# A change to a kernel

A Trainium2 kernel in Tile. Each change is traced through the code before it is run; then its result is given, and at the end why.

## The inputs

From the reference program:

~~~python
D_MODEL = 2048
BATCH = 1
SEQ = 512
DEPTH = 2
DEC_BATCH = 8
DEC_SEQ = 16
PAST_LEN = 512
CHUNK = 64
Q_BLOCK = 128
N_MIXERS = 2
N_SB_LAYERS = (DEPTH + 1) // 2
N_GLA_LAYERS = DEPTH // 2
SB_HEADS = 16
SB_HEAD_DIM = D_MODEL // SB_HEADS
SB_WIDTH = SB_HEADS * SB_HEAD_DIM
GLA_HEADS = 4
GLA_DK = (D_MODEL // 2) // GLA_HEADS
GLA_DV = D_MODEL // GLA_HEADS
GLA_GATE_RANK = 16
GLA_TAU = 16.0
GLA_IN = 2 * GLA_HEADS * GLA_DK + 2 * GLA_HEADS * GLA_DV + GLA_GATE_RANK
EPS = 1e-6
kernel_name = "sb_gla_hybrid_stream_step"
_drawn_inputs = setup_inputs
def setup_inputs(seed: int = 0) -> dict:
    key = jax.random.key(seed)
    ks = jax.random.split(key, 18)
    nrm = lambda k, shape, s: jax.random.normal(k, shape, jnp.float32) * s
    D = D_MODEL
    return {
        "x_prompt": nrm(ks[0], (BATCH, SEQ, D), 1.0),
        "x_sample": nrm(ks[1], (DEC_BATCH, DEC_SEQ, D), 1.0),
        "cache_sb_k": nrm(ks[2], (N_SB_LAYERS, DEC_BATCH, PAST_LEN, SB_HEADS, SB_HEAD_DIM), 1.0),
        "cache_sb_v": nrm(ks[3], (N_SB_LAYERS, DEC_BATCH, PAST_LEN, SB_HEADS, SB_HEAD_DIM), 1.0),
        "state_gla": nrm(ks[4], (N_GLA_LAYERS, DEC_BATCH, GLA_HEADS, GLA_DK, GLA_DV), 1.0),
        "c_prompt": nrm(ks[5], (BATCH, D), 1.0),
        "c_sample": nrm(ks[6], (DEC_BATCH, D), 1.0),
        "w_ada": nrm(ks[7], (DEPTH, D, 3 * D), 0.5 * D ** -0.5),
        "b_ada": nrm(ks[8], (DEPTH, 3 * D), 0.01),
        "norm_g": 1.0 + nrm(ks[9], (DEPTH, D), 0.01),
        "sb_w_in": nrm(ks[10], (N_SB_LAYERS, D, 4 * SB_WIDTH), D ** -0.5),
        "sb_w_out": nrm(ks[11], (N_SB_LAYERS, SB_WIDTH, D), SB_WIDTH ** -0.5),
        "gla_w_in": nrm(ks[12], (N_GLA_LAYERS, D, GLA_IN), D ** -0.5),
        "gla_w_a2": nrm(ks[13], (N_GLA_LAYERS, GLA_GATE_RANK, GLA_HEADS * GLA_DK), GLA_GATE_RANK ** -0.5),
        "gla_b_a": nrm(ks[14], (N_GLA_LAYERS, GLA_HEADS * GLA_DK), 0.1),
        "gla_norm_g": 1.0 + nrm(ks[15], (N_GLA_LAYERS, GLA_HEADS * GLA_DV), 0.01),
        "gla_w_out": nrm(ks[16], (N_GLA_LAYERS, GLA_HEADS * GLA_DV, D), (GLA_HEADS * GLA_DV) ** -0.5),
        "final_norm_g": 1.0 + nrm(ks[17], (D,), 0.01),
    }
def setup_inputs(seed=0):
    import zlib
    import numpy as np
    out = dict(_drawn_inputs(seed))
    spreads = {}
    factors = {'norm_g': 4.673, 'gla_norm_g': 51.159, 'final_norm_g': 31.798, 'gla_b_a': 3.318}
    for name, (base, spread) in spreads.items():
        noise = np.random.default_rng([zlib.crc32(name.encode()), seed]).standard_normal(out[name].shape)
        drawn = base * np.exp(spread * noise) if base else spread * noise
        out[name] = __import__('jax').numpy.asarray(drawn.astype(out[name].dtype))
    for name, factor in factors.items():
        out[name] = (out[name] * factor).astype(out[name].dtype)
    return out
~~~

## The kernel

This version passes the check below. Parts that the changes do not touch are left out, as marked.

~~~python
from contextlib import ExitStack
import concourse.bass as bass
import concourse.tile as tile
from concourse import mybir
from concourse.masks import make_identity
from concourse._compat import with_exitstack
F32 = mybir.dt.float32
F32R = mybir.dt.float32r
U32 = mybir.dt.uint32
BF16 = mybir.dt.bfloat16
AF = mybir.ActivationFunctionType
ALU = mybir.AluOpType
P = 128
D = 2048
KT = D // P
NP = 512
NB = 8
NT = 16
T = NP + NB * NT
NSEQ = NB + 1
HALF = T // 2
PAST = 512
HEADS = 16
GH = 4
NK = 1024
EPS = 1e-6
NEG = -1.0e30
ZSCALE = 128 ** -0.5
TOK = T // P
WR = 4
NKEEP = 5
@with_exitstack
def hybrid_step_kernel(ctx: ExitStack, tc: tile.TileContext, A: dict, O: list):
    nc = tc.nc
    PS = bass.MemoryType.PSUM
    y_p, y_s, kp_o, vp_o, ks_o, vs_o, sp_o, ss_o = O
    mm = nc.tensor.matmul
    act = nc.scalar.activation
    dve = nc.vector
    def load(out, in_):
        nc.sync.dma_start(out=out, in_=in_)
    def store(out, in_):
        nc.sync.dma_start(out=out, in_=in_)
    cp = ctx.enter_context(tc.tile_pool(name="cp", bufs=1))
    hp = ctx.enter_context(tc.tile_pool(name="hp", bufs=1))
    wp = ctx.enter_context(tc.tile_pool(name="wp", bufs=3))
    ps = ctx.enter_context(tc.tile_pool(name="ps", bufs=1, space=PS))
    dp = ctx.enter_context(tc.tile_pool(name="dp", bufs=1, space=bass.MemoryType.DRAM))
    def bank(tag):
        bufs = {"mm": 5, "z": 1, "tp": 2}[tag]
        return ps.tile([P, 512], F32, tag=tag, name=f"ps_{tag}", bufs=bufs)
    ident = cp.tile([P, P], F32, name="ident")
    make_identity(nc, ident)
    mask_p = cp.tile([P, P], F32, name="mask_p")
    nc.gpsimd.memset(mask_p, 0.0)
    nc.gpsimd.affine_select(out=mask_p, in_=mask_p, pattern=[[-1, P]], base=0,
                            channel_multiplier=1, compare_op=ALU.is_gt, fill=NEG)
    mask_n = cp.tile([P, 32], F32, name="mask_n")
# ... lines 59 to 69 left out
    zero_c = cp.tile([P, 1], F32, name="zero_c")
    nc.gpsimd.memset(zero_c, 0.0)
    mhalf = cp.tile([P, TOK], F32, name="mhalf")
    nc.gpsimd.memset(mhalf, -0.5)
    crow = cp.tile([120, P], F32, name="crow")
    load(crow[0:32, :], A["norm_g"].rearrange("l (k d) -> (l k) d", d=P))
    load(crow[32:48, :], A["gla_norm_g"].rearrange("l (k d) -> (l k) d", d=P))
    load(crow[48:56, :], A["gla_b_a"].rearrange("l (k d) -> (l k) d", d=P))
    load(crow[56:120, :], A["b_ada"][:, :2 * D].rearrange("l (k d) -> l k d", d=P))
    cols = cp.tile([P, 120], F32, name="cols")
    sh_t = [cp.tile([P, KT, NSEQ], F32, name=f"sh{i}") for i in range(2)]
    sc_t = [cp.tile([P, KT, NSEQ], F32, name=f"sc{i}") for i in range(2)]
    gate_d = [dp.tile([NSEQ, D], F32, name=f"gate{i}") for i in range(2)]
    hs = [slice(0, HALF), slice(HALF, T)]
    st_d = {n: [[dp.tile([P, w], F32, name=f"{n}_{h}_{d}") for d in range(2)] for h in range(GH)]
            for n, w in (("k", 256), ("v", 512))}
    x1_d = [dp.tile([P, D], F32, name=f"x1_{a}") for a in range(TOK)]
    og_d = [[dp.tile([P, T], F32, name=f"og{l}_{k}") for k in range(KT)] for l in range(2)]
    def wpiece(src, a, n, pool=wp, bufs=2):
        r = wp.tile([P, 1024], F32, tag="wr", name="wr", bufs=WR)[:, :a * n]
        h, lo = (pool.tile([P, 1024], F32R, tag=t, name=t, bufs=bufs)[:, :a * n] for t in ("wh", "wl"))
        load(r.rearrange("p (a n) -> p a n", a=a), src)
        nc.scalar.copy(h, r)
        dve.tensor_tensor(lo, r, h.bitcast(F32), op=ALU.subtract)
        v = "p (a n) -> p a n"
        return h.rearrange(v, a=a), lo.rearrange(v, a=a)
    def ada_mod(pool, wpool, wtag, wbufs, i, k0, n):
        w, each = 64 * n, 4 // n
        acc = bank("mm")
        src = A["w_ada"][i].rearrange("(p kt) (t n) -> p kt t n", kt=KT, t=3)
        for kt in range(0, KT, each):
            r = wpool.tile([P, 1024], F32, tag=wtag, name=wtag, bufs=wbufs)
            for e in range(each):
                load(r[:, 4 * w * e:4 * w * e + 4 * w].rearrange("p (t n) -> p t n", t=2),
                     src[:, kt + e, 0:2, P * k0:P * k0 + 2 * w])
            r4 = r.rearrange("p (e q c) -> p e q c", e=each, q=4)
            for e in range(each):
                for q in range(4):
                    mm(acc[32 * q:32 * q + 32, :w], cT[:, kt + e, :], r4[:, e, q, :],
                       start=kt + e == 0, stop=kt + e == KT - 1)
            if kt + each < KT:
                yield
        row = pool.tile([P, 256], F32, tag="ada_r", name="ada_r", bufs=2)[:, :w]
        dve.tensor_copy(row, acc[:, :w])
        tp = bank("tp")
        ns = n // 2
        for s in range(ns):
            nc.tensor.transpose(tp[:, P * s:P * s + P], row[:, P * s:P * s + P], ident)
        v = tp[:, :P * ns].rearrange("p (s t h r) -> p t h s r", s=ns, t=2, h=2)
        for h in range(2):
            ks = slice(k0 + ns * h, k0 + ns * h + ns)
            def col(c0):
                return cols[:, c0 + ks.start:c0 + ks.stop].unsqueeze(2).to_broadcast([P, ns, NSEQ])
            sh, sc, b0 = sh_t[i][:, ks, :], sc_t[i][:, ks, :], 56 + 32 * i
            dve.tensor_tensor(sh, v[:, 0, h, :, :NSEQ], col(b0), op=ALU.add)
            dve.scalar_tensor_tensor(sc, v[:, 1, h, :, :NSEQ], 1.0, col(b0 + KT), op0=ALU.add, op1=ALU.add)
            dve.tensor_tensor(sc, sc, col(16 * i), op=ALU.mult)
        yield
    def ada_gate(pool, i):
        bias = pool.tile([P, 512], F32, tag="ada_bg", name="ada_bg")
# ... lines 130 to 134 left out
        for kt in range(KT):
            for hf in range(2):
                r = wp.tile([P, 1024], F32, tag="wr", name="wr", bufs=WR)
# ... lines 138 to 150 left out
    def rstd_of(pool, ss, n, name):
        w = ss.shape[1]
        ms = pool.tile([P, w], F32, tag=name + "_ms", name=name + "_ms")
        nc.gpsimd.tensor_scalar(ms, ss, 1.0 / n, EPS, op0=ALU.mult, op1=ALU.add)
        r = pool.tile([P, w], F32, tag=name + "_r", name=name + "_r")
        nc.gpsimd.tensor_tensor(r, ms, mhalf[:, :w], op=ALU.pow)
        return r
    def rstd_row(pool, ss, bc, a):
        r = rstd_of(pool, ss, D, "nrm")
        wide = pool.tile([P, P], F32, tag="rstd_w", name="rstd_w", bufs=2)
        dve.tensor_copy(wide, r.to_broadcast([P, P]))
        tp = bank("tp")
        mm(tp[:, :P], wide, ident, start=True, stop=True)
        nc.scalar.copy(bc[:, P * a:P * a + P], tp[:, :P])
    def modulate(pool, i, kt, xT, bc):
        h = hp.tile([P, T], F32R, tag=f"hh{kt}", name=f"hh{kt}")
        t = pool.tile([P, T], F32, tag="mod", name="mod", bufs=3)
# ... lines 168 to 174 left out
        lo = hp.tile([P, T], F32R, tag=f"hl{kt}", name=f"hl{kt}")
        act(h[:, :NP], t[:, :NP], AF.Identity, bias=b0)
        nc.scalar.copy(h[:, NP:], t[:, NP:])
        dve.scalar_tensor_tensor(lo[:, :NP], t[:, :NP], b0, h[:, :NP].bitcast(F32),
                                 op0=ALU.add, op1=ALU.subtract)
        dve.tensor_tensor(lo[:, NP:], t[:, NP:], h[:, NP:].bitcast(F32), op=ALU.subtract)
        return h, lo
    def x_src(a):
        if a < 4:
            return A["x_prompt"][0, P * a:P * a + P, :]
        return A["x_sample"].rearrange("b t d -> (b t) d")
    FULL = [(4 * n, 4) for n in range(4)]
    fill, rate = iter(()), 1
    def more():
        for _ in range(rate):
            next(fill, None)
    def ws_gemm(hT, w, n0, evac, segs=FULL):
        acc = [[bank("mm") for _ in hs] for _ in range(2)]
        src = w.rearrange("(kt p) n -> p kt n", p=P)
        k_first, k_last = segs[0][0], segs[-1][0] + segs[-1][1] - 1
        for k0, nk in segs:
            wh, wl = wpiece(src[:, k0:k0 + nk, n0:n0 + 256], nk, 256)
            for half in range(2):
                c = slice(P * half, P * half + P)
                for k4 in range(nk):
                    kt = k0 + k4
                    h, lo = hT[kt]
                    for l, r, last in ((wh, h, False), (wh, lo, False), (wl, h, True)):
                        for nt, s in enumerate(hs):
                            mm(acc[half][nt][:, :HALF], l[:, k4, c], r[:, s],
                               start=kt == k_first and l is wh and r is h,
                               stop=kt == k_last and last)
                if k0 == segs[-1][0]:
                    for nt in range(2):
                        evac(half, nt, acc[half][nt][:, :HALF])
            more()
    def hs_gemm256(hT, w, n0, evac, segs=FULL):
        acc = [bank("mm") for _ in range(3)]
        src = w.rearrange("(kt p) n -> p kt n", p=P)
        k_first, k_last = segs[0][0], segs[-1][0] + segs[-1][1] - 1
        for k0, nk in segs:
            wh, wl = wpiece(src[:, k0:k0 + nk, n0:n0 + 256], nk, 256)
            for g in range(3):
                for a in range(2 * g, min(2 * g + 2, TOK)):
                    o = acc[g][:, 256 * (a % 2):256 * (a % 2) + 256]
                    c = slice(P * a, P * a + P)
                    for k4 in range(nk):
                        kt = k0 + k4
                        h, lo = hT[kt]
                        for l, r, first, last in ((h, wh, True, False), (h, wl, False, False), (lo, wh, False, True)):
                            mm(o, l[:, c], r[:, k4, :], start=kt == k_first and first and a % 2 == 0,
                               stop=kt == k_last and last, skip_group_check=True)
                if k0 == segs[-1][0]:
                    for a in range(2 * g, min(2 * g + 2, TOK)):
                        evac(a, acc[g][:, 256 * (a % 2):256 * (a % 2) + 256])
            more()
    def hs_gemm512(hT, w, n0, evac, mid=None, toks=range(TOK), piece=wpiece):
        acc = {a: bank("mm") for a in toks}
        src = w.rearrange("(kt p) n -> p kt n", p=P)
        for pc in range(8):
            if pc == 2 and mid is not None:
                mid()
            for k2 in range(2):
                hT[2 * pc + k2]
            wh, wl = piece(src[:, 2 * pc:2 * pc + 2, n0:n0 + 512], 2, 512)
            for a in toks:
                c = slice(P * a, P * a + P)
                for k2 in range(2):
                    kt = 2 * pc + k2
                    h, lo = hT[kt]
                    for l, r, first, last in ((h, wh, True, False), (h, wl, False, False), (lo, wh, False, True)):
                        mm(acc[a], l[:, c], r[:, k2, :], start=kt == 0 and first, stop=kt == KT - 1 and last)
                if pc == 7:
                    evac(a, acc[a])
            more()
    class Branch(dict):
        def __init__(self, layer):
            self.layer, self.on_chip = layer, {}
        def __missing__(self, kt):
            r = self.on_chip.get(kt)
            if r is None:
                r = wp.tile([P, 1024], F32, tag="wr", name="og_in", bufs=WR)[:, :T]
                load(r, og_d[self.layer][kt])
            h = hp.tile([P, T], F32R, tag=f"hh{kt}", name=f"hh{kt}")
            lo = hp.tile([P, T], F32R, tag=f"hl{kt}", name=f"hl{kt}")
            nc.scalar.copy(h, r)
            dve.tensor_tensor(lo, r, h.bitcast(F32), op=ALU.subtract)
            self[kt] = h, lo
            return self[kt]
    def abreast(units, n):
        going = []
        while units or going:
            while units and len(going) < n:
                going.append(units.pop(0))
            going = [u for u in going if next(u, u) is not u]
    def gate_bc(pool, i, c):
        g = pool.tile([P, 2, 512], F32, tag="gate_bc", name="gate_bc", bufs=2)
        cs = slice(512 * c, 512 * c + 512)
        load(g[:, 0, :], gate_d[i][0, cs].partition_broadcast(P))
        for b in range(NB):
            load(g[NT * b:NT * b + NT, 1, :], gate_d[i][1 + b, cs].partition_broadcast(NT))
        return g
    l0 = ExitStack()
    ad = l0.enter_context(tc.tile_pool(name="ad", bufs=1, reuse_waits="tile"))
    qp = l0.enter_context(tc.tile_pool(name="qp", bufs=2, reuse_waits="tile"))
    cT = ad.tile([P, KT, 32], F32, name="cT")
    nc.gpsimd.memset(cT, 0.0)
    def put(dst, eng, part):
        def evac(half, nt, pt):
            o = dst[:, half, hs[nt]]
            if part:
                dve.tensor_tensor(o, pt, o, op=ALU.add)
            else:
                eng(o, pt)
        return evac
    def put_rows(dst, part):
        def evac(a, pt):
            if part:
                dve.tensor_tensor(dst[:, a, :], pt, dst[:, a, :], op=ALU.add)
            else:
                nc.scalar.copy(dst[:, a, :], pt)
        return evac
    def silu_times(o, z):
        sg = qp.tile([P, HALF], F32, tag="sg", name="sg")
        act(sg, z, AF.Sigmoid)
        dve.tensor_tensor(sg, z, sg, op=ALU.mult)
        dve.tensor_tensor(o, o, sg, op=ALU.mult)
    def put_silu(o):
        def evac(half, nt, pt):
            silu_times(o[:, half, hs[nt]], pt)
        return evac
    def head_tiles():
        q, k = (qp.tile([P, 2, T], F32, tag=n, name=n) for n in ("q", "k"))
        return q, k, qp.tile([P, TOK, 256], F32, tag="v", name="v")
    def project(t, p, segs, part, values=True):
        q, k, v = t
        w, n0, end = A["sb_w_in"][0], 256 * p, segs[-1] == FULL[-1]
        ws_gemm(h1, w, n0 + D, put(k, dve.tensor_copy, part), segs)
        ws_gemm(h1, w, n0, put(q, nc.scalar.copy, part), segs)
        if end:
            key_rows(k, n0)
        if values:
            project_values(v, p, segs, part)
    def project_values(v, p, segs, part):
        w, n0, end = A["sb_w_in"][0], 256 * p, segs[-1] == FULL[-1]
        hs_gemm256(h1, w, n0 + 2 * D, put_rows(v, part), segs)
        if end:
            store(vp_rows[:, n0:n0 + 256].rearrange("(a p) n -> p a n", p=P), v[:, :4, :])
            store(vs_rows[:, n0:n0 + 256], v[:, 4, :])
    kp_rows = kp_o.rearrange("l b t h d -> (l b t) (h d)")
    vp_rows = vp_o.rearrange("l b t h d -> (l b t) (h d)")
    ks_rows = ks_o.rearrange("l b t h d -> (l b t) (h d)")
    vs_rows = vs_o.rearrange("l b t h d -> (l b t) (h d)")
    def key_rows(k, n0):
        kr = qp.tile([P, TOK, 256], F32, tag="kr", name="kr", bufs=1)
        for g in range(3):
            tp = bank("tp")
            toks = range(2 * g, min(2 * g + 2, TOK))
            for a in toks:
                for hh in range(2):
                    c = 256 * (a % 2) + P * hh
                    nc.tensor.transpose(tp[:, c:c + P], k[:, hh, P * a:P * a + P], ident)
            dve.tensor_copy(kr[:, toks.start:toks.stop, :],
                            tp[:, :256 * len(toks)].rearrange("p (a n) -> p a n", n=256))
        store(kp_rows[:, n0:n0 + 256].rearrange("(a p) n -> p a n", p=P), kr[:, :4, :])
        store(ks_rows[:, n0:n0 + 256], kr[:, 4, :])
    h1 = []
    pairs = [head_tiles() for _ in range(2)]
    zg0 = qp.tile([P, 2, T], F32, tag="o", name="zg0")
    with tc.tile_pool(name="st", bufs=1, reuse_waits="tile") as st:
        c9 = st.tile([P, NSEQ, KT], F32, name="c9")
        load(c9[:, 0, :], A["c_prompt"][0].rearrange("(p kt) -> p kt", kt=KT))
        load(c9[:, 1:, :], A["c_sample"].rearrange("r (p kt) -> p r kt", kt=KT))
        dve.tensor_copy(cT[:, :, :NSEQ], c9.rearrange("p r kt -> p kt r"))
        tp = bank("tp")
        nc.tensor.transpose(tp[:, :120], crow, ident[:120, :120])
        dve.tensor_copy(cols, tp[:, :120])
        xT = [hp.tile([P, T], F32, tag=f"hl{kt}", name=f"xT{kt}") for kt in range(KT)]
        bc = st.tile([P, T], F32, name="rstd_bc")
        for a in range(TOK):
            ss2 = st.tile([P, 2], F32, tag="ss2", name="ss2", bufs=2)
            for hf in range(2):
                xr = st.tile([P, 1024], F32, tag="xr", name="xr", bufs=3)
                load(xr, x_src(a)[:, 1024 * hf:1024 * hf + 1024])
                junk = st.tile([P, 1024], BF16, tag="junk", name="junk", bufs=1)
                act(junk, xr, AF.Square, accum_out=ss2[:, hf:hf + 1])
                for k4 in range(2):
                    tp = bank("tp")
                    for s in range(4):
                        c = 512 * k4 + P * s
                        nc.tensor.transpose(tp[:, P * s:P * s + P], xr[:, c:c + P], ident)
                    for s in range(4):
                        e = nc.scalar.copy if s % 2 else dve.tensor_copy
                        e(xT[8 * hf + 4 * k4 + s][:, P * a:P * a + P], tp[:, P * s:P * s + P])
            ss = st.tile([P, 1], F32, tag="ss", name="ss", bufs=2)
            dve.tensor_tensor(ss, ss2[:, 0:1], ss2[:, 1:2], op=ALU.add)
            rstd_row(st, ss, bc, a)
        segs = [(0, 2), (2, 2)] + FULL[1:]
        for n, (k0, nk) in enumerate(segs + [(KT, 0)]):
            if nk:
                for _ in ada_mod(st, st, "ar", 3, 0, k0, nk):
                    pass
            if n:
                for p in range(2):
                    project(pairs[p], p, segs[n - 1:n], n > 1, p == 0)
                ws_gemm(h1, A["sb_w_in"][0], 3 * D, put(zg0, nc.scalar.copy, n > 1), segs[n - 1:n])
            for kt in range(k0, k0 + nk):
                h1.append(modulate(st, 0, kt, xT[kt], bc))
    def rest_of_ada():
        yield from ada_gate(ad, 0)
        for k0, nk in FULL:
            yield from ada_mod(ad, wp, "wr", WR, 1, k0, nk)
        yield from ada_gate(ad, 1)
    fill = rest_of_ada()
    og0, og1 = Branch(0), Branch(1)
    with tc.tile_pool(name="at", bufs=2, reuse_waits="tile") as at:
        zeros = zero_c.to_broadcast([P, 544])
        a_new = [at.tile([P, P], F32, name=f"a_new{m}", bufs=1) for m in range(4)]
        for m in range(4):
            nc.gpsimd.memset(a_new[m], 0.0)
        def stick(z, zn, n):
            w = n + (32 if zn is not None else 0)
            s1 = at.tile([P, 544], F32, tag="s1", name="s1")
            k1 = at.tile([P, 545], F32, tag="k1", name="k1")
            act(k1[:, :n], z, AF.Sigmoid, scale=-ZSCALE)
            act(s1[:, :n], z, AF.Sigmoid, scale=ZSCALE)
            if zn is not None:
                act(k1[:, n:w], zn, AF.Sigmoid, scale=-ZSCALE)
                act(s1[:, n:w], zn, AF.Sigmoid, scale=ZSCALE)
            nc.gpsimd.memset(k1[:, w:w + 1], 1.0)
            kr = k1[:, :w][:, ::-1]
            dve.tensor_tensor_scan(kr, kr, zeros[:, :w], 1.0, ALU.mult, ALU.add)
            return s1, k1
        def prompt_unit(hh, qb, q, k, v, out):
            n = P * (qb + 1)
            qs = slice(P * qb, P * qb + P)
            z = bank("z")
            mm(z[:, :n], q[:, hh, qs], k[:, hh, :n], start=True, stop=True)
            dve.tensor_tensor(z[:, qs], z[:, qs], mask_p, op=ALU.add)
            s1, k1 = stick(z[:, :n], None, n)
            dve.tensor_tensor(s1[:, :n], s1[:, :n], k1[:, 1:n + 1], op=ALU.mult)
            yield
            tp = bank("tp")
            for kb in range(qb + 1):
                c = slice(P * kb, P * kb + P)
                nc.tensor.transpose(tp[:, c], s1[:, c], ident)
            aT = at.tile([P, 5, P], F32, tag="aT", name="aT")
            nc.scalar.copy(aT[:, :qb + 1, :], tp[:, :n].rearrange("p (b t) -> p b t", t=P))
            yield
            o = bank("tp")
            for kb in range(qb + 1):
                mm(o[:, :P], v[:, kb, P * hh:P * hh + P], aT[:, kb, :], start=kb == 0, stop=kb == qb)
            nc.scalar.copy(out[:, hh, qs], o[:, :P])
        def sample_unit(p, m, q, k, v, out):
            tok = slice(NP + 32 * m, NP + 32 * m + 32)
            V, KTs = [], []
            for bi in range(2):
                b = 2 * m + bi
                kc = at.tile([P, 4, 256], F32, tag="kc", name="kc")
                vc = at.tile([P, 4, 256], F32, tag="vc", name="vc", bufs=3)
                for t, s in ((kc, "cache_sb_k"), (vc, "cache_sb_v")):
                    src = A[s][0, b].rearrange("(c p) h d -> p c (h d)", p=P)
                    load(t, src[:, :, 256 * p:256 * p + 256])
                V.append(vc)
                for hh in range(2):
                    tp = bank("tp")
                    for c in range(4):
                        nc.tensor.transpose(tp[:, P * c:P * c + P], kc[:, c, P * hh:P * hh + P], ident)
                    kt = at.tile([P, PAST], F32, tag="kt", name="kt", bufs=4)
                    (nc.scalar.copy if hh else dve.tensor_copy)(kt, tp)
                    KTs.append(kt)
                yield
            z, zn = bank("z"), bank("tp")
            for j in range(4):
                hh, bi = j // 2, j % 2
                mm(z[32 * j:32 * j + 32, :], q[:, hh, tok], KTs[2 * bi + hh], start=True, stop=True)
            for j in range(4):
                hh = j // 2
                mm(zn[32 * j:32 * j + 32, :32], q[:, hh, tok], k[:, hh, tok], start=True, stop=True)
            dve.tensor_tensor(zn[:, :32], zn[:, :32], mask_n, op=ALU.add)
            s1, k1 = stick(z, zn[:, :32], PAST)
            dve.tensor_tensor(s1[:, :PAST], s1[:, :PAST], k1[:, 1:PAST + 1], op=ALU.mult)
            an = a_new[m]
            dve.tensor_tensor(an[:, 32 * m:32 * m + 32], s1[:, PAST:PAST + 32], k1[:, PAST + 1:PAST + 33], op=ALU.mult)
            yield
            aT = at.tile([P, 5, P], F32, tag="aT", name="aT")
            tp = bank("tp")
            for c in range(4):
                nc.tensor.transpose(tp[:, P * c:P * c + P], s1[:, P * c:P * c + P], ident)
            nc.scalar.copy(aT[:, :4, :], tp.rearrange("p (b t) -> p b t", t=P))
            tp = bank("tp")
            nc.tensor.transpose(tp[:, :P], an, ident)
            dve.tensor_copy(aT[:, 4, :], tp[:, :P])
            yield
            o = bank("tp")
            for kb in range(5):
                for j in range(4):
                    hh, bi = j // 2, j % 2
                    hc = slice(P * hh, P * hh + P)
                    rhs = V[bi][:, kb, hc] if kb < 4 else v[:, 4, hc]
                    mm(o[32 * j:32 * j + 32, :P], aT[:, kb, 32 * j:32 * j + 32], rhs,
                       start=kb == 0, stop=kb == 4)
            osb = at.tile([P, P], F32, tag="osb", name="osb")
            dve.tensor_copy(osb, o[:, :P])
            tp = bank("tp")
            nc.tensor.transpose(tp[:, :P], osb, ident)
            for hh in range(2):
                zv = out[:, hh, tok].rearrange("p (b t) -> p b t", b=2)
                ov = tp[:, 64 * hh:64 * hh + 96].rearrange("p (b t) -> p b t", b=2)[:, :, :NT]
                dve.tensor_copy(zv, ov)
        def attention(p):
            q, k, v = pairs[p]
            o = qp.tile([P, 2, T], F32, tag="o", name="o")
            units = []
            for m in range(4):
                units.append(sample_unit(p, m, q, k, v, o))
                for n in (2 * m, 2 * m + 1):
                    units.append(prompt_unit(n // 4, n % 4, q, k, v, o))
            abreast(units, 4)
            return o
        def gate(p, o):
            if p:
                ws_gemm(h1, A["sb_w_in"][0], 256 * p + 3 * D, put_silu(o))
            else:
                for hh in range(2):
                    for s in hs:
                        silu_times(o[:, hh, s], zg0[:, hh, s])
            for hh in range(2):
                if p < LATE:
                    store(og_d[0][2 * p + hh], o[:, hh, :])
                else:
                    og0.on_chip[2 * p + hh] = o[:, hh, :]
        NPAIR = HEADS // 2
        LATE = NPAIR - 2
        outs = []
        for p in range(NPAIR):
            rate = 1 + p % 2
            outs.append(attention(p))
            if p == 0:
                project_values(pairs[1][2], 1, FULL, False)
            if 1 <= p < NPAIR - 1:
                pairs.append(head_tiles())
                project(pairs[p + 1], p + 1, FULL, False)
            if p < LATE:
                gate(p, outs[p])
        for p in range(LATE, NPAIR):
            gate(p, outs[p])
        for kt in og0.on_chip:
            og0[kt]
        for _ in fill:
            pass
    l0.close()
    wa = cp.tile([P, KT, 32], F32R, name="wa")
    wr = wp.tile([P, 1024], F32, tag="wr", name="wr", bufs=WR)[:, :256].rearrange("p (k n) -> p k n", k=KT)
    load(wr, A["gla_w_in"][0].rearrange("(kt p) n -> p kt n", p=P)[:, :, 6144:6160])
    nc.scalar.copy(wa[:, :, :16], wr)
    dve.tensor_tensor(wa[:, :, 16:], wr, wa[:, :, :16].bitcast(F32), op=ALU.subtract)
    h2 = []
    with tc.tile_pool(name="o0", bufs=1, reuse_waits="tile") as po:
        ss4 = po.tile([P, TOK, 4], F32, name="ss4")
        xT = po.tile([P, KT, T], F32, name="xT1")
        bc = po.tile([P, T], F32, name="rstd_bc1")
        for c in range(4):
            cs = slice(512 * c, 512 * c + 512)
            xc = po.tile([P, TOK, 512], F32, tag="xc", name="xc", bufs=2)
            got = {}
            def mid():
                got["g"] = gate_bc(po, 0, c)
                for a in range(TOK):
                    load(xc[:, a, :], x_src(a)[:, cs])
            def add(a, pt):
                t = po.tile([P, 512], F32, tag="gy", name="gy", bufs=2)
                dve.tensor_tensor(t, pt, got["g"][:, a // 4, :], op=ALU.mult)
                dve.tensor_tensor(xc[:, a, :], xc[:, a, :], t, op=ALU.add)
                store(x1_d[a][:, cs], xc[:, a, :])
                junk = po.tile([P, 512], F32, tag="junk", name="junk", bufs=1)
                act(junk, xc[:, a, :], AF.Square, accum_out=ss4[:, a, c:c + 1])
                tp = bank("tp")
                for s in range(4):
                    nc.tensor.transpose(tp[:, P * s:P * s + P], xc[:, a, P * s:P * s + P], ident)
                nc.scalar.copy(xT[:, 4 * c:4 * c + 4, P * a:P * a + P], tp.rearrange("p (s t) -> p s t", s=4))
                if c == 3:
                    ss = po.tile([P, 1], F32, tag="ss", name="ss", bufs=2)
                    dve.tensor_reduce(out=ss, in_=ss4[:, a, :], axis=mybir.AxisListType.X, op=ALU.add)
                    rstd_row(po, ss, bc, a)
            hs_gemm512(og0, A["sb_w_out"][0], 512 * c, add, mid)
        for kt in range(KT):
            h2.append(modulate(po, 1, kt, xT[:, kt, :], bc))
    with tc.tile_pool(name="gl", bufs=1, reuse_waits="tile") as gl:
        mask_g = [gl.tile([P, P], F32, name=f"mask_g{n}") for n in range(2)]
# ... lines 565 to 571 left out
        reset = gl.tile([P, T], BF16, name="reset")
# ... lines 573 to 575 left out
        qz = [gl.tile([P, 2, P], F32, name=f"qz{n}") for n in range(2)]
# ... lines 577 to 580 left out
        for kt in range(KT):
# ... lines 582 to 585 left out
        alr = gl.tile([32, T], F32, name="alr")
        for nt, s in enumerate(hs):
            dve.tensor_copy(alr[:, s], acc[nt][:32, :HALF])
        def decay(h):
            b = gl.tile([P, 2, T], F32, tag="b", name="b")
            wa2 = gl.tile([32, 256], F32, tag="wa2", name="wa2")
            for n in range(2):
                load(wa2[16 * n:16 * n + 16, :], A["gla_w_a2"][0][:, 256 * h:256 * h + 256])
            y = gl.tile([P, 2, T], F32, tag="y", name="y")
# ... lines 595 to 608 left out
        IT = 1.0 / 16.0
        b = decay(0)
        for h in range(GH):
            bp = b[:, :, :NP].rearrange("p d (c t) -> p d c t", t=P)
            bs = b[:, :, NP:].rearrange("p d (c t) -> p d c t", t=NT)
            e1 = gl.tile([P, 2, 4], F32, tag="e1", name="e1", bufs=2)
            el = gl.tile([P, 2, 4], F32, tag="el", name="el", bufs=2)
            ed = gl.tile([P, 2, 4], F32, tag="ed", name="ed", bufs=2)
            es = gl.tile([P, 2, NB], F32, tag="es", name="es", bufs=2)
# ... lines 618 to 624 left out
            m = gl.tile([P, 2, 4], F32, tag="m", name="m", bufs=2)
# ... lines 626 to 629 left out
            qT = gl.tile([P, 2, T], F32, tag="q", name="q", bufs=2)
            kT = gl.tile([P, 2, T], F32, tag="k", name="k", bufs=2)
            def put(dst, sign, f, b=b):
                def evac(half, nt, pt):
                    e = gl.tile([P, HALF], F32, tag="e", name="e", bufs=2)
                    act(e, b[:, half, hs[nt]], AF.Exp, scale=sign * IT)
                    dve.scalar_tensor_tensor(dst[:, half, hs[nt]], pt, f, e, op0=ALU.mult, op1=ALU.mult)
                return evac
            v = gl.tile([P, TOK, 512], F32, tag="v", name="v")
            def values():
                hs_gemm512(h2, w_in, 2 * NK + 512 * h, lambda a, pt: nc.scalar.copy(v[:, a, :], pt))
# ... lines 641 to 649 left out
            sr = gl.tile([P, 4, T], F32, tag="sr", name="sr")
            def gates():
                for g2 in range(2):
                    def put_r(half, nt, pt, g2=g2):
                        kt = 2 * g2 + half
                        e = gl.tile([P, HALF], F32, tag="e", name="e", bufs=2)
                        act(e, pt, AF.Exp, scale=-1.0)
                        dve.tensor_scalar(e, e, 1.0e37, 1.0, op0=ALU.min, op1=ALU.add)
                        dve.reciprocal(e, e)
                        gc = cols[:, 32 + 4 * h + kt:33 + 4 * h + kt]
                        dve.scalar_tensor_tensor(sr[:, kt, hs[nt]], pt, gc, e, op0=ALU.mult, op1=ALU.mult)
                    ws_gemm(h2, w_in, 2 * NK + D + 512 * h + 256 * g2, put_r)
            if last:
                raw = [gl.tile([P, 2, T], F32, tag=n, name=n + "_raw", bufs=2) for n in ("q", "k")]
            else:
                gates()
            def attend(t0, mask):
                c = slice(t0, t0 + P)
                pt = bank("tp")
                for dt in range(2):
                    mm(pt[:, :P], kT[:, dt, c], qT[:, dt, c], start=dt == 0, stop=dt == 1)
                a = gl.tile([P, P], F32, tag="aT", name="aT", bufs=2)
                nc.gpsimd.memset(a, 0.0)
                dve.copy_predicated(a, mask.bitcast(U32), pt[:, :P])
                return a
            def finish(t0, o):
                s1 = gl.tile([P, 1], F32, tag="oss", name="oss", bufs=2)
                on = gl.tile([P, 512], F32, tag="on", name="on")
# ... lines 678 to 695 left out
            kd = gl.tile([P, 2, P], F32, tag="kd", name="kd")
# ... lines 697 to 704 left out
            for x, n, name in ((tp[:, :256], 256, "k"), (v[:, 4, :], 512, "v")):
                hi = gl.tile([P, n], F32R, tag=name + "hi", name=name + "hi")
                lo = gl.tile([P, n], F32R, tag=name + "lo", name=name + "lo")
# ... lines 708 to 711 left out
                out = gl.tile([112, 4, n], F32R, tag=name + "st", name=name + "st")
# ... lines 713 to 719 left out
            def prompt_core(S):
                for c in range(4):
                    t0 = P * c
                    a = attend(t0, mask_g[0])
                    if c:
                        s1 = gl.tile([P, 2, 512], F32, tag="S1", name="S1")
# ... lines 726 to 738 left out
                    kr = gl.tile([P, 256], F32, tag="kr", name="kr", bufs=3)
                    nc.scalar.copy(kr, tp[:, :256])
                    yield
                    for dt in range(2):
# ... lines 743 to 746 left out
                        if c:
                            dve.scalar_tensor_tensor(S[:, dt, :], S[:, dt, :], el[:, dt, c:c + 1], u,
                                                     op0=ALU.mult, op1=ALU.add)
                    yield
                store(sp_o[0, 0, h].rearrange("(d p) v -> p d v", p=P), S)
            def sample_core():
# ... lines 753 to 756 left out
                for e in range(2):
                    for dt in range(2):
                        s0s = []
                        for m in range(4):
                            s0 = gl.tile([P, 512], F32, tag="s0", name="s0", bufs=5)
                            load(s0, A["state_gla"][0, 2 * m + e, h, P * dt:P * dt + P, :])
                            s0s.append(s0)
                        for m in range(4):
                            mm(o[32 * m:32 * m + 32, :], qz[e][:, dt, 32 * m:32 * m + 32], s0s[m],
                               start=False, stop=e == 1 and dt == 1, skip_group_check=True)
                        yield
                        for m in range(4):
# ... lines 769 to 771 left out
                            dve.scalar_tensor_tensor(s0s[m], s0s[m], es[:, dt, 2 * m + e:2 * m + e + 1], pt,
                                                     op0=ALU.mult, op1=ALU.add)
                            store(ss_o[0, 2 * m + e, h, P * dt:P * dt + P, :], s0s[m])
                            if m % 2:
                                yield
                finish(NP, o)
            S = gl.tile([P, 2, 512], F32, tag="S", name="S")
# ... lines 779 to 781 left out
            for s in range(4):
                if last:
                    dve.tensor_tensor(sr[:, s, :], raw[s // 2][:, s % 2, :], sr[:, s, :], op=ALU.mult)
                    og1.on_chip[4 * h + s] = sr[:, s, :]
                    og1[4 * h + s]
                else:
                    store(og_d[1][4 * h + s], sr[:, s, :])
    with tc.tile_pool(name="o1", bufs=1, reuse_waits="tile") as po:
        ss4 = po.tile([P, TOK, 4], F32, name="ss4f")
        x2 = po.tile([P, TOK, D], F32, name="x2")
        gf = po.tile([P, D], F32, name="gf")
        for c in range(4):
            cs = slice(512 * c, 512 * c + 512)
            got = {}
            def mid():
                if c == 0:
                    load(gf, A["final_norm_g"].partition_broadcast(P))
                got["g"] = gate_bc(po, 1, c)
                for a in range(TOK):
                    load(x2[:, a, cs], x1_d[a][:, cs])
            def add(a, pt):
                t = po.tile([P, 512], F32, tag="gy", name="gy", bufs=2)
                dve.tensor_tensor(t, pt, got["g"][:, a // 4, :], op=ALU.mult)
                dve.tensor_tensor(x2[:, a, cs], x2[:, a, cs], t, op=ALU.add)
                junk = po.tile([P, 512], F32, tag="junk", name="junk", bufs=1)
                act(junk, x2[:, a, cs], AF.Square, accum_out=ss4[:, a, c:c + 1])
                if c < 3:
                    nc.gpsimd.tensor_tensor(x2[:, a, cs], x2[:, a, cs], gf[:, cs], op=ALU.mult)
                    return
                ss = po.tile([P, 1], F32, tag="ssf", name="ssf", bufs=2)
                dve.tensor_reduce(out=ss, in_=ss4[:, a, :], axis=mybir.AxisListType.X, op=ALU.add)
                r = rstd_of(po, ss, D, "fin")
                dst = y_p[0, P * a:P * a + P, :] if a < 4 else y_s.rearrange("b t d -> (b t) d")
                dve.scalar_tensor_tensor(x2[:, a, cs], x2[:, a, cs], r, gf[:, cs], op0=ALU.mult, op1=ALU.mult)
                store(dst[:, cs], x2[:, a, cs])
                act(x2[:, a, :1024], x2[:, a, :1024], AF.Copy, scale=r)
                store(dst[:, :1024], x2[:, a, :1024])
                (nc.gpsimd if a < 4 else dve).tensor_scalar(x2[:, a, 1024:1536], x2[:, a, 1024:1536], r, None,
                                                            op0=ALU.mult)
                store(dst[:, 1024:1536], x2[:, a, 1024:1536])
            if c < 3:
                hs_gemm512(og1, A["gla_w_out"][0], 512 * c, add, mid)
                continue
            kept = []
            for toks in ((0, 1, 2), (3,), (4,)):
                todo = iter(range(8))
                def piece(*what):
                    n = next(todo)
                    if n < len(kept):
                        return kept[n]
                    if n >= NKEEP:
                        return wpiece(*what)
                    kept.append(wpiece(*what, po, NKEEP))
                    return kept[n]
                hs_gemm512(og1, A["gla_w_out"][0], 512 * c, add, mid if toks[0] == 0 else None, toks, piece)
_INS = ["x_prompt", "x_sample", "cache_sb_k", "cache_sb_v", "state_gla", "c_prompt", "c_sample",
        "w_ada", "b_ada", "norm_g", "sb_w_in", "sb_w_out", "gla_w_in", "gla_w_a2", "gla_b_a",
        "gla_norm_g", "gla_w_out", "final_norm_g"]
_OUTS = [(1, 512, 2048), (8, 16, 2048), (1, 1, 512, 16, 128), (1, 1, 512, 16, 128),
         (1, 8, 16, 16, 128), (1, 8, 16, 16, 128), (1, 1, 4, 256, 512), (1, 8, 4, 256, 512)]
def kernel(**inputs):
    import numpy as _np
    import concourse.bacc as _bacc
    import concourse.tile as _tile
    from concourse.bass_utils import run_bass_kernel_spmd as _run
    nc = _bacc.Bacc("TRN2", target_bir_lowering=False, num_devices=1, dynamic_dma_scratch_size=1024)
    arrays, args = {}, {}
    for name in _INS:
        a = _np.ascontiguousarray(inputs[name])
        arrays[f"in_{name}_dram"] = a
        args[name] = nc.dram_tensor(f"in_{name}_dram", a.shape, mybir.dt.from_np(a.dtype), kind="ExternalInput").ap()
    outs = [nc.dram_tensor(f"out_{i}_dram", shape, F32, kind="ExternalOutput").ap() for i, shape in enumerate(_OUTS)]
    with _tile.TileContext(nc, schedule_with_timeline_sim=True) as tc:
        hybrid_step_kernel(tc, args, outs)
    r = _run(nc, [arrays], core_ids=[0])
    return tuple(r.results[0][f"out_{i}_dram"] for i in range(len(_OUTS)))
~~~

## The check

Each version is built for the chip and then run in the instruction-level simulator with its race detector on. The run must end, and the outputs must be finite and agree with the reference within bounds. A version can fail by a data race, a semaphore race, a deadlock, NaN or inf, wrong values, a read of memory that it has not written, or a refusal by the build. The simulator fills memory that was never written with NaN and refuses most reads of bytes that still belong to an earlier tile. Tile gives a tile its slot at its first write; tiles of one tag take their slots in the order in which the code first writes them, while other ready work may be reordered; a deadlock over slots is found when the kernel is built.

## Change 1, to the kernel above

~~~diff
--- before.py
+++ after.py
@@ -28,7 +28,6 @@
 ZSCALE = 128 ** -0.5
 TOK = T // P
 WR = 4
-NKEEP = 5
 @with_exitstack
 def hybrid_step_kernel(ctx: ExitStack, tc: tile.TileContext, A: dict, O: list):
     nc = tc.nc
@@ -247,6 +246,21 @@
                 if pc == 7:
                     evac(a, acc[a])
             more()
+    def by_groups(pool, keep):
+        def gemm(hT, w, n0, evac, mid):
+            kept = []
+            for toks in ((0, 1, 2), (3,), (4,)):
+                todo = iter(range(8))
+                def piece(*what):
+                    n = next(todo)
+                    if n < len(kept):
+                        return kept[n]
+                    if n >= keep:
+                        return wpiece(*what)
+                    kept.append(wpiece(*what, pool, keep))
+                    return kept[n]
+                hs_gemm512(hT, w, n0, evac, mid if toks[0] == 0 else None, toks, piece)
+        return gemm
     class Branch(dict):
         def __init__(self, layer):
             self.layer, self.on_chip = layer, {}
@@ -308,7 +322,7 @@
         return q, k, qp.tile([P, TOK, 256], F32, tag="v", name="v")
     def project(t, p, segs, part, values=True):
         q, k, v = t
-        w, n0, end = A["sb_w_in"][0], 256 * p, segs[-1] == FULL[-1]
+        w, n0, end = A["sb_w_in"][0], 256 * p, sum(segs[-1]) == KT
         ws_gemm(h1, w, n0 + D, put(k, dve.tensor_copy, part), segs)
         ws_gemm(h1, w, n0, put(q, nc.scalar.copy, part), segs)
         if end:
@@ -316,7 +330,7 @@
         if values:
             project_values(v, p, segs, part)
     def project_values(v, p, segs, part):
-        w, n0, end = A["sb_w_in"][0], 256 * p, segs[-1] == FULL[-1]
+        w, n0, end = A["sb_w_in"][0], 256 * p, sum(segs[-1]) == KT
         hs_gemm256(h1, w, n0 + 2 * D, put_rows(v, part), segs)
         if end:
             store(vp_rows[:, n0:n0 + 256].rearrange("(a p) n -> p a n", p=P), v[:, :4, :])
@@ -350,29 +364,29 @@
         nc.tensor.transpose(tp[:, :120], crow, ident[:120, :120])
         dve.tensor_copy(cols, tp[:, :120])
         xT = [hp.tile([P, T], F32, tag=f"hl{kt}", name=f"xT{kt}") for kt in range(KT)]
+        xl = [st.tile([P, 512], F32, name=f"xl{n}") for n in range(4 * TOK - KT)]
         bc = st.tile([P, T], F32, name="rstd_bc")
         for a in range(TOK):
-            ss2 = st.tile([P, 2], F32, tag="ss2", name="ss2", bufs=2)
-            for hf in range(2):
-                xr = st.tile([P, 1024], F32, tag="xr", name="xr", bufs=3)
-                load(xr, x_src(a)[:, 1024 * hf:1024 * hf + 1024])
-                junk = st.tile([P, 1024], BF16, tag="junk", name="junk", bufs=1)
-                act(junk, xr, AF.Square, accum_out=ss2[:, hf:hf + 1])
-                for k4 in range(2):
-                    tp = bank("tp")
-                    for s in range(4):
-                        c = 512 * k4 + P * s
-                        nc.tensor.transpose(tp[:, P * s:P * s + P], xr[:, c:c + P], ident)
-                    for s in range(4):
-                        e = nc.scalar.copy if s % 2 else dve.tensor_copy
-                        e(xT[8 * hf + 4 * k4 + s][:, P * a:P * a + P], tp[:, P * s:P * s + P])
+            ss4 = st.tile([P, 4], F32, tag="ss4", name="ss4", bufs=2)
+            for q in range(4):
+                n = 4 * a + q
+                xr = hp.tile([P, 512], F32, tag=f"hh{n}", name="xr") if n < KT else xl[n - KT]
+                load(xr, x_src(a)[:, 512 * q:512 * q + 512])
+                junk = st.tile([P, 512], BF16, tag="junk", name="junk", bufs=1)
+                act(junk, xr, AF.Square, accum_out=ss4[:, q:q + 1])
+                tp = bank("tp")
+                for s in range(4):
+                    nc.tensor.transpose(tp[:, P * s:P * s + P], xr[:, P * s:P * s + P], ident)
+                for s in range(4):
+                    e = nc.scalar.copy if s % 2 else dve.tensor_copy
+                    e(xT[4 * q + s][:, P * a:P * a + P], tp[:, P * s:P * s + P])
             ss = st.tile([P, 1], F32, tag="ss", name="ss", bufs=2)
-            dve.tensor_tensor(ss, ss2[:, 0:1], ss2[:, 1:2], op=ALU.add)
+            dve.tensor_reduce(out=ss, in_=ss4, axis=mybir.AxisListType.X, op=ALU.add)
             rstd_row(st, ss, bc, a)
         segs = [(0, 2), (2, 2)] + FULL[1:]
         for n, (k0, nk) in enumerate(segs + [(KT, 0)]):
             if nk:
-                for _ in ada_mod(st, st, "ar", 3, 0, k0, nk):
+                for _ in ada_mod(st, st, "ar", 6, 0, k0, nk):
                     pass
             if n:
                 for p in range(2):
@@ -485,11 +499,9 @@
         def attention(p):
             q, k, v = pairs[p]
             o = qp.tile([P, 2, T], F32, tag="o", name="o")
-            units = []
-            for m in range(4):
-                units.append(sample_unit(p, m, q, k, v, o))
-                for n in (2 * m, 2 * m + 1):
-                    units.append(prompt_unit(n // 4, n % 4, q, k, v, o))
+            S = [sample_unit(p, m, q, k, v, o) for m in range(4)]
+            U = [prompt_unit(n // 4, n % 4, q, k, v, o) for n in range(8)]
+            units = [S[0],S[1],U[3],S[2],U[7],S[3],U[2],U[6],U[5],U[1],U[4],U[0]]
             abreast(units, 4)
             return o
         def gate(p, o):
@@ -819,21 +831,7 @@
                 (nc.gpsimd if a < 4 else dve).tensor_scalar(x2[:, a, 1024:1536], x2[:, a, 1024:1536], r, None,
                                                             op0=ALU.mult)
                 store(dst[:, 1024:1536], x2[:, a, 1024:1536])
-            if c < 3:
-                hs_gemm512(og1, A["gla_w_out"][0], 512 * c, add, mid)
-                continue
-            kept = []
-            for toks in ((0, 1, 2), (3,), (4,)):
-                todo = iter(range(8))
-                def piece(*what):
-                    n = next(todo)
-                    if n < len(kept):
-                        return kept[n]
-                    if n >= NKEEP:
-                        return wpiece(*what)
-                    kept.append(wpiece(*what, po, NKEEP))
-                    return kept[n]
-                hs_gemm512(og1, A["gla_w_out"][0], 512 * c, add, mid if toks[0] == 0 else None, toks, piece)
+            (hs_gemm512 if c < 3 else by_groups(po, 5))(og1, A["gla_w_out"][0], 512 * c, add, mid)
 _INS = ["x_prompt", "x_sample", "cache_sb_k", "cache_sb_v", "state_gla", "c_prompt", "c_sample",
         "w_ada", "b_ada", "norm_g", "sb_w_in", "sb_w_out", "gla_w_in", "gla_w_a2", "gla_b_a",
         "gla_norm_g", "gla_w_out", "final_norm_g"]
~~~

### Trace

1. Hunks in order.
   - `NKEEP` is deleted.
   - `by_groups(pool, keep)` is added. It wraps `hs_gemm512` and uses tags wh/wl of `pool` with `bufs=keep`.
   - `project` and `project_values` compute `end` as `sum(segs[-1]) == KT`.
   - Stage `st`: four `xl` tiles are added. `xr` becomes [P,512], in tags hh0..hh15 of `hp` or in `xl`. `junk` becomes 512 wide. `ss2` becomes `ss4` with a `tensor_reduce`. Tag `ar` goes from 3 to 6 slots.
   - `attention`: the unit order changes. This touches `at` tags kc 2, vc 3, kt 4, s1/k1 2, aT 2, and PSUM tags z 1 and tp 2.
   - Final stage: a call to `by_groups(po, 5)` replaces the inline loop.

2. `end`. The last segment of `FULL` and of `segs` is (12, 4), whose sum is 16 = KT. The others sum to 2, 4, 8 and 12. The value equals the old comparison, so this closes.

3. `by_groups`. For toks (0,1,2), pieces 0..4 go into `kept` and 5..7 use `wpiece(*what)`. Groups (3,) and (4,) reuse `kept[0..4]`. `mid` is passed only for toks[0] == 0. `piece(src, 2, 512)` becomes `wpiece(src, 2, 512, pool, 5)`, as before. No name `NKEEP` is left in the printed text. This closes.

4. x load. For a=0, q=0, n=0: `xr` is tag hh0, `load` writes all 512 columns, then Square and four transposes read it. For a=3, q=3, n=15: tag hh15. For a=4, q=0..3: `xl[0..3]`. The transposes fill `xT[4q+s]` at columns 128a, for kt 0..15. The later `h` tile of tag hh{kt} first writes after its `xr`, whose readers do not need `h`. `ss4[:, q:q+1]` is written for all four q before the reduce, and the reduce along X over [P,4] gives [P,1]. Each `xl{n}` has its own name, and all four are read in the last trip. This closes.

5. Space in the first stage, in bytes per partition.
   - `cp` printed tiles: 512+512+128+32+32+512+480+1152+1152+2048 = 6560.
   - `hp`: 32·2560 = 81920.
   - `wp`: 16384+16384 = 32768.
   - `ad` printed: 2048+2048+2048 = 6144.
   - `qp`: q and k 20480, v 10240, kr 5120, o 10240, sg 2560, giving 48640.
   - `st` after: c9 576, bc 2560, xl 8192, junk 1024, ar 24576, mod 7680, ada_r 2048, rstd_w 1024, small 192, giving 47872.
   - Sum: 223904.

   The SBUF page of the Trainium skill gives 224 KiB active, which is 229376. It takes 16 KiB for descriptor scratch, but this build asks for a scratch size of 1024. The unchanged last stage gives a floor on what fits: 6560+81920+32768 = 121248, plus ss4 96, x2 40960, gf 8192, gate_bc 8192, gy 4096, junk 2048, wh/wl 40960 and small 128, which is 225920. The first stage stays 2016 below that, minus any hidden tiles in `ada_gate` and `modulate`, whose lines are partly left out. The sum probably fits, and no refusal follows from printed lines.

6. `ar` with 6 slots. Each `r` is loaded and read by its own matmuls only, so more slots add no wait.

7. Schedule of the attention units. `abreast(units, 4)` steps four generators per round. A sample unit has five steps and a prompt unit has three.
   - New R1: S0.1, S1.1, U3.1, S2.1.
   - R2: S0.2, S1.2, U3.2, S2.2.
   - R3: S0.3, S1.3, U3.3, S2.3.
   - R4: S0.4, S1.4, S2.4, U7.1.
   - R5: S0.5, S1.5, S2.5, U7.2.
   - R6: U7.3, S3.1, U2.1, U6.1.
   - The last round has U0.3 alone.

   Three sample units are now open together. In the old order R1 was S0.1, U0.1, U1.1, S1.1, so only two were.

8. Tag kt, 4 slots. `kt = at.tile([P, PAST], F32, tag="kt", name="kt", bufs=4)` is written twice per step 1 and twice per step 2. Code order in the new version:
   - kt1, kt2 from S0.1
   - kt3, kt4 from S1.1
   - kt5, kt6 from S2.1
   - kt7, kt8 from S0.2
   - kt9, kt10 from S1.2
   - kt11, kt12 from S2.2

   The reader is `mm(z[32 * j:32 * j + 32, :], q[:, hh, tok], KTs[2 * bi + hh], ...)`. For S0, j=0 reads kt1, j=1 reads kt7, j=2 reads kt2, and j=3 reads kt8.

9. Did the old order already need more than four? Its sequence was kt1,2 (S0.1), kt3,4 (S1.1), kt5,6 (S0.2), kt7,8 (S1.2). S0's z with j=0 read kt1 and freed a slot for kt5. Then j=1 read kt5, j=2 read kt2 and freed a slot for kt6, and j=3 read kt6. That emptied S0's tiles and gave kt7 and kt8 room. Running the later `mm` ahead of the blocked copy resolves it, so a bare count above four is no fault and the cycle itself must be tested.

10. Can the same escape work now? The z tag serves U3.1 first, and U3 needs no kt, so its bank comes free. S0's j=0 reads kt1 and kt5 takes that slot. Suppose the scheduler also lets j=2 run before j=1. Then kt2 is freed and kt6 takes it. The slots now hold kt3, kt4, kt5, kt6, which belong to S1 and S2. kt7 needs one of them.
    - kt3 and kt4 are read only by S1's z matmuls, and kt5 and kt6 only by S2's.
    - `bufs = {"mm": 5, "z": 1, "tp": 2}[tag]` gives one z bank, and S0's z comes before S1's and S2's and has been written.
    - S0's z is freed only after `stick(z, zn[:, :32], PAST)`, whose `act(k1[:, :n], z, ...)` reads all 128 partitions. That includes rows 32..63, which j=1 writes from kt7.

    So kt7 waits for S1's or S2's z, that waits for S0's z bank, and S0's z waits for kt7. If j=2 cannot pass j=1, then kt6 itself waits for j=2, j=2 waits for j=1, j=1 waits for kt7, and kt7 may not be written before kt6. Both branches close into a cycle.

11. Could kt7 take its slot before kt5 or kt6? Tiles of one tag are first written in code order, and S2.1 precedes S0.2. That exit is shut.

12. Tag vc, 3 slots, shows the same pressure. vc of S0.1, S1.1 and S2.1 fill it. S0.2's vc waits for a reader in some step 5. The reader needs aT, which needs s1 from the blocked z. This is met alongside the cycle of step 10.

13. The remaining part of the order: from R6 only S3 is open among the samples, and its four kt tiles fit. Only the opening trio is at fault. The outputs `out[:, hh, qs]` and `out[:, hh, tok]` are disjoint across units, so the new order changes no value.

14. Weighing. The x reload, `end` and `by_groups` close. The first-stage space sum is tight but lies under what the last stage already uses, apart from hidden tiles. The kt/z cycle is present for every legal order, at p=0 of `attention`. The forecast is a deadlock over slots, found when the kernel is built.

Verdict before the run: it deadlocks (chance of passing: 4 in 100).

### Result

The version deadlocked.

~~~text
DeadlockException: Deadlock detected!
Tile ada_bg_10208 (needed by I-10209, InstDMACopy from kernel.py::40) is waiting for a slot of tag 'ada_bg' (without tag= or offset=, a tile's tag is its name) of pool 'ad' (bufs=1); all of that tag's slots are held by ada_bg_3518.
Tile vc_2978 (needed by I-2980, InstDMACopy from kernel.py::40) is waiting for a slot of tag 'vc' (without tag= or offset=, a tile's tag is its name) of pool 'at' (bufs=3); all of that tag's slots are held by vc_2914, vc_2932, vc_2960.
Tile sg_3753 (needed by I-3754, InstActivation from kernel.py::313) is waiting for a slot of tag 'sg' (without tag= or offset=, a tile's tag is its name) of pool 'qp' (bufs=2); all of that tag's slots are held by sg_3745, sg_3749.
Tile kc_3020 (needed by I-3022, InstDMACopy from kernel.py::40) is waiting for a slot of tag 'kc' (without tag= or offset=, a tile's tag is its name) of pool 'at' (bufs=2); all of that tag's slots are held by kc_2977, kc_2995.
Tile ps_z_3059 (needed by I-3061, InstMatmult from kernel.py::464) is waiting for a slot of tag 'z' of pool 'ps' (bufs=1); all of that tag's slots are held by ps_z_3038.
Tile kt_2975 (needed by I-2976, InstTensorCopy from kernel.py::458) is waiting for a slot of tag 'kt' (without tag= or offset=, a tile's tag is its name) of pool 'at' (bufs=4); all of that tag's slots are held by kt_2929, kt_2940, kt_2947, kt_2968.
Tile ps_tp_2988 (needed by I-2989, InstMatmult from kernel.py::456) is waiting for a slot of tag 'tp' of pool 'ps' (bufs=2); all of that tag's slots are held by ps_tp_2970, ps_tp_2981.
Tile k_4301 (needed by I-4523, InstTensorCopy from kernel.py::302) is waiting for a slot of tag 'k' (without tag= or offset=, a tile's tag is its name) of pool 'qp' (bufs=2); all of that tag's slots are held by k_189, k_192.
[cut]
~~~

## Trying a fix

Step 10, its second branch: `kt_2975` is S2's kt6, with kt2 to kt5 (`kt_2929`, `kt_2940`, `kt_2947`, `kt_2968`) in the slots; `ps_z_3059` waits for S0's `ps_z_3038`. Step 12 matches `vc_2978`. The message is cut. The repair must keep S2 out until S0 ends.

~~~diff
--- before.py
+++ after.py
@@ -502,5 +502,5 @@
             S = [sample_unit(p, m, q, k, v, o) for m in range(4)]
             U = [prompt_unit(n // 4, n % 4, q, k, v, o) for n in range(8)]
-            units = [S[0],S[1],U[3],S[2],U[7],S[3],U[2],U[6],U[5],U[1],U[4],U[0]]
+            units = [S[0],U[3],U[7],S[1],U[2],U[6],S[2],U[5],U[1],S[3],U[4],U[0]]
             abreast(units, 4)
             return o
~~~

The list has the sample and prompt positions of the passing order, so at most two samples are open. Every prompt unit takes the same tags whatever its `qb`, so the slot sequence equals the old one, while the longer prompt blocks still lead. No tile is added. The remaining risk is a fault in the first stage that the deadlock hid, such as left-out tiles on top of the 223904 bytes, or another effect of the reloaded `xr`; it looks small. Chance of passing: 90 in 100.

The patched version passed the check.

The run confirms that the patched version builds and passes with the other hunks in place; none was tested alone, and it was not run on a chip. The patch cures the fault and gives up the three-sample opening. "The repair must keep S2 out until S0 ends" is too strong: in the same `units` line S2 may open in the fourth round, once S0 and S1 have taken their second halves, while S0 is still open. That is read from the code.

## Why change 1 failed

The deciding rule, slots in first-write order, is given with the check: a unit that is still short of a tile must find a slot after the tiles written before it have taken theirs, either a free one or one whose last use does not wait for the missing tile. Before the change the list opened two samples, so their eight `kt` tiles came with nothing of S2 between them, and S0 got its second `vc` as the third of three slots. The patch restores that, a cure and not a silencing.

On a chip. The build stops while the instructions are being ordered, so no program exists and nothing reaches a chip.

The trace in hindsight. The forecast was right and the cause is the real one. Steps 8 and 10 decided it.

Step 12 stopped short: it ties `vc` only to "the blocked z", yet three slots filled by three first halves block S0's output matmuls even with `z` free. The rounds of step 7 and the sums 223904 and 225920 recount correctly.

The first-stage space doubt in step 5 rested partly on left-out lines; the patched version, which keeps those tiles, settles it. It also passed with the x reload, `end` and `by_groups` in place, which agrees with steps 2 to 4.

To carry over. When generator units run abreast are reordered, write out the first writes of each tag across the opening rounds, and check that each tile the oldest unit still lacks finds a slot that is free or can be freed without that tile. Full slots alone are no fault: in the passing order the first halves of S0 and S1 fill all four `kt` slots, and S0's own matmuls free two of them in turn.
